# A change to a kernel

A Trainium2 kernel in Tile for eight cores. Each change is traced through the code before it is run; then its result is given, and at the end why.

## The inputs

From the reference program:

~~~python
D_MODEL = 1024
BATCH = 1
SEQ = 512
DEPTH = 2
GRID_W = 64
CTX_LEN = 256
D_MIX = D_MODEL
N_GROUPS_MIX = 4
GROUP_W = D_MIX // N_GROUPS_MIX
D_FF = 4 * D_MODEL
NORM_EPS = 1e-6
GN_EPS = 1e-5
CONV_K = 31
CONV_NORM_GROUPS = 4
RW_HEAD = 64
RW_HEADS = GROUP_W // RW_HEAD
RW_DECAY_LORA = 64
RW_A_LORA = 64
RW_GATE_LORA = 128
RW_LNX_EPS = 64e-5
POOL_WINDOWS = (2, 4, 8, 16)
POOL_CH = GROUP_W // len(POOL_WINDOWS)
MLA_HEADS = 4
MLA_NOPE = 64
MLA_ROPE = 32
MLA_V = 64
MLA_Q_RANK = 256
MLA_KV_RANK = 128
ROPE_BASE = 10000.0
Q_BLOCK = 128
N_CONV_IN = 2 * GROUP_W
N_POOL_IN = GROUP_W
N_Q_IN = MLA_Q_RANK
N_RW_IN = 3 * GROUP_W + RW_GATE_LORA + 2 * RW_DECAY_LORA + 2 * RW_A_LORA
N_KV_IN = MLA_KV_RANK + MLA_ROPE
OFF_POOL = N_CONV_IN
OFF_Q = OFF_POOL + N_POOL_IN
OFF_RW = OFF_Q + N_Q_IN
OFF_KV = OFF_RW + N_RW_IN
P_IN = OFF_KV + N_KV_IN
RW_R = 0
RW_K = GROUP_W
RW_V = 2 * GROUP_W
RW_G = 3 * GROUP_W
RW_W = RW_G + RW_GATE_LORA
RW_A = RW_W + 2 * RW_DECAY_LORA
~~~

The reference program's inputs, by name, type and shape, before any split over the cores:

~~~text
x: bfloat16 [1, 512, 1024]
c: bfloat16 [1, 1024]
ctx: bfloat16 [1, 256, 1024]
c_ctx: bfloat16 [1024]
ada_w: bfloat16 [2, 1024, 6144]
ada_b: bfloat16 [2, 6144]
norm1_g: bfloat16 [2, 1024]
norm2_g: bfloat16 [2, 1024]
w_in: bfloat16 [2, 1024, 2336]
w_out: bfloat16 [2, 1024, 1024]
conv_dw: bfloat16 [2, 31, 256]
conv_db: bfloat16 [2, 256]
conv_gn_g: bfloat16 [2, 256]
conv_gn_b: bfloat16 [2, 256]
conv_pw: bfloat16 [2, 256, 256]
pool_w: bfloat16 [2, 4, 64, 64]
pool_scale: bfloat16 [2, 256]
rw_mu_prev: bfloat16 [2, 1152]
rw_mu_next: bfloat16 [2, 1152]
rw_w0: bfloat16 [2, 2, 256]
rw_w2: bfloat16 [2, 2, 64, 256]
rw_a0: bfloat16 [2, 2, 256]
rw_a2: bfloat16 [2, 2, 64, 256]
rw_g2: bfloat16 [2, 128, 256]
rw_kk: bfloat16 [2, 256]
rw_ka: bfloat16 [2, 256]
rw_rk: bfloat16 [2, 4, 64]
rw_lnx_g: bfloat16 [2, 256]
rw_lnx_b: bfloat16 [2, 256]
mla_qn_g: bfloat16 [2, 256]
mla_wuq: bfloat16 [2, 256, 384]
mla_kvn_g: bfloat16 [2, 128]
mla_wukv: bfloat16 [2, 128, 512]
mlp_w1: bfloat16 [2, 1024, 4096]
mlp_w2: bfloat16 [2, 4096, 1024]
final_g: bfloat16 [1024]
~~~

## The kernel

This version passes the check below. Parts that the changes do not touch are left out, as marked.

~~~python
import contextlib
import numpy as np
import ml_dtypes
import concourse.bass as bass
from concourse import mybir
F = mybir.ActivationFunctionType
A = mybir.AluOpType
AX = mybir.AxisListType
BF = mybir.dt.bfloat16
F32 = mybir.dt.float32
G8 = [list(range(8))]
ALL8 = ("core_a", "core_b", "hbm")
HD = ("core_a", "core_b")
CDEC = 0.5 * float(np.exp(-0.5))
def input_shard_spec():
    return {
        "x": (None, ALL8, None),
        "ctx": (None, ALL8, None),
        "ada_w": (None, None, ALL8),
        "ada_b": (None, ALL8),
        "mlp_w1": (None, None, ALL8),
        "mlp_w2": (None, ALL8, None),
# ... lines 23 to 30 left out
def host_tables():
# ... lines 32 to 45 left out
        pos = np.arange(64)
# ... lines 47 to 64 left out
    return cb.astype(ml_dtypes.bfloat16), cf
def bc(ap, axis, n):
    a = ap.unsqueeze(axis)
    shp = list(a.shape)
    shp[axis] = n
    return a.broadcast_to(shp)
def kernel(tc, ins, outs):
    nc = tc.nc
    V, S, P, T, DQ = nc.vector, nc.scalar, nc.gpsimd, nc.tensor, nc.sync
# ... lines 74 to 79 left out
    QS = [slice(0, 64), slice(64, 128)]
    MAN = {mybir.EngineType.PE, mybir.EngineType.DVE, mybir.EngineType.Activation, mybir.EngineType.Pool}
    SYNC = mybir.DependencyInfo(mybir.DependencyClass.Sync, mybir.DependencyReason.DATA)
    hd64 = (pid // 2) * 64
    d64 = (pid % 2) * 64
    with tc.sbuf_pool(name="sb", bufs=1) as sb, tc.psum_pool(name="pA", bufs=4) as pA, \
            tc.psum_pool(name="pB", bufs=2) as pB, tc.psum_pool(name="pC", bufs=2) as pC:
        def st(name, shape, dt=BF, tag=None):
            return sb.tile(list(shape), dt, name=name, tag=tag or name)
        def pa(dt=F32):
            return pA.tile([128, 512 if dt == F32 else 1024], dt, tag="a", name="psa")
        def pb(dt=F32):
            return pB.tile([128, 512 if dt == F32 else 1024], dt, tag="b", name="psb")
        def pc(dt=F32):
            return pC.tile([128, 512 if dt == F32 else 1024], dt, tag="c", name="psc")
        def mm(out, lhsT, rhs, start=True, stop=True):
            return T.matmul(out, lhsT, rhs, start=start, stop=stop, skip_group_check=True)
        def tr(out, in_, ident):
            return T.transpose(out, in_, ident)
        def act(out, in_, f, **k):
            return S.activation(out, in_, f, **k)
        def tt(out, a, b, op, eng=None):
            return (eng or V).tensor_tensor(out=out, in0=a, in1=b, op=op)
        def ts(out, a, s1, s2, op0, op1=A.bypass, eng=None):
            return (eng or V).tensor_scalar(out, a, s1, s2, op0, op1)
        def stt(out, a, s, b, op0, op1):
            return V.scalar_tensor_tensor(out=out, in0=a, scalar=s, in1=b, op0=op0, op1=op1)
        def exchange(pairs):
            with tc.collective(replica_groups=G8, shared_outs=[o for o, _, _ in pairs], sems=1) as cc:
                (recv,) = cc.sems
                inc = 0
                for o, i, k in pairs:
                    inc += cc.remote_dma_broadcast_einops(o, i, remote_sem=recv, **k)
                cc.wait_inc(recv, inc, acquire=[o for o, _, _ in pairs])
        cin = st("cin", [16, 128])
        DQ.dma_start(out=cin[0:8, :], in_=ins["c"][0].rearrange("(k p) -> k p", p=128))
        S.dma_start(out=cin[8:16, :], in_=ins["c_ctx"][:].rearrange("(k p) -> k p", p=128))
        ident = st("ident", [128, 128])
        S.dma_start(out=ident[:], in_=id_d[:, :])
        r128 = lambda ap: ap.rearrange("l (k p) -> k l p", p=128)
        RA = st("prowA", [32, 2, 128])
# ... lines 121 to 124 left out
        S.dma_start(out=RA[16:22], in_=r128(ins["ada_b"]))
        S.dma_start(out=RA[0:8], in_=r128(ins["norm1_g"]))
        S.dma_start(out=RA[8:16], in_=r128(ins["norm2_g"]))
# ... lines 128 to 133 left out
        P.dma_start(out=cb[:], in_=cb_d[bass.ds(pid, 1)].rearrange("a p f -> (a p) f"))
        cf = st("cf", [128, 259], F32)
        P.dma_start(out=cf[:], in_=cf_d[bass.ds(pid, 1)].rearrange("a p f -> (a p) f"))
        TRI = cb[:, 0:128]
        mQA = cb[:, 128:256]
        mUR = cb[:, 256:384]
        mINC = cb[:, 320:384]
        mUo = cb[:, 384:448]
# ... lines 142 to 144 left out
        cosT = cf[0:96, 2:34]
        sinT = cf[0:96, 34:66]
# ... lines 147 to 186 left out
        SEG = ((0, 0, 64), (1, 64, 96))
        def load_params():
            R = st("prow", [85, 2, 128])
# ... lines 190 to 200 left out
            SW = {}
# ... lines 202 to 227 left out
        def load_poolw():
            for g in range(4):
                o = 64 * (g % 2)
                DQ.dma_start(out=SW["poolw"][o:o + 64, :, g // 2, o:o + 64], in_=ins["pool_w"][:, g].rearrange("l p c -> p l c"))
        def conv_diags(l, eng):
            cvd = st("cvd", [128, 62, 64])
            for j in range(0, 62, 16):
                n = min(16, 62 - j)
                tt(cvd[:, j:j + n, :], bc(I2, 1, n), bc(pars[:, l, j:j + n], 2, 64), A.mult, eng=eng)
            return cvd
        def load_in(l, dep=None):
            W = {}
            wi = ins["w_in"][l].rearrange("(k p) c -> p k c", p=128)
            W["rwg"] = st("w_rwg", [128, 8, 1152])
            for k in range(0, 8, 2):
                later(dep, W["rwg"][:, k:k + 2, :], wi[:, k:k + 2, 1024:2176])
            W["qkv"] = st("w_qkv", [128, 8, 416])
            later(dep, W["qkv"][:, :, 0:256], wi[:, :, 768:1024])
            later(dep, W["qkv"][:, :, 256:416], wi[:, :, 2176:2336])
            for nm in ("w2d", "a2d", "w0", "poolw"):
                W[nm] = SW[nm][:, l]
            return W
        def load_cp(l, W):
            wi = ins["w_in"][l].rearrange("(k p) c -> p k c", p=128)
            W["cp"] = st("w_cp", [128, 8, 768], tag="big2")
            for k in range(0, 8, 4):
                DQ.dma_start(out=W["cp"][:, k:k + 4, :], in_=wi[:, k:k + 4, 0:768])
        def later(dep, out, in_):
            d = DQ.dma_start(out=out, in_=in_)
            if dep is not None:
                tc.add_manual_dep(d.ins, dep.ins.name, SYNC, reason="weights behind the exchange")
        def load_mix(l, W, dep):
            W["wukv"] = st("wukv", [128, 512])
            later(dep, W["wukv"][:], ins["mla_wukv"][l])
            W["wuq"] = st("wuq", [128, 2, 384])
            later(dep, W["wuq"][:], ins["mla_wuq"][l].rearrange("(k p) c -> p k c", p=128))
            W["g2"] = st("g2", [128, 256])
            later(dep, W["g2"][:], ins["rw_g2"][l])
            W["pw"] = st("pw", [128, 2, 256])
            later(dep, W["pw"][:], ins["conv_pw"][l].rearrange("(k p) c -> p k c", p=128))
        def load_out(l, W, dep):
            W["out"] = st("w_out", [128, 8, 1024])
            wo = ins["w_out"][l].rearrange("(k p) c -> p k c", p=128)
            for k in range(0, 8, 2):
                later(dep, W["out"][:, k:k + 2, :], wo[:, k:k + 2, :])
        def load_mlp(l, W, dep):
            W["w1"] = st("w1", [128, 8, 512])
            w1 = ins["mlp_w1"][l].rearrange("(k p) c -> p k c", p=128)
            W["w2"] = st("w2", [128, 4, 1024])
            w2 = ins["mlp_w2"][l].rearrange("(k p) c -> p k c", p=128)
            for k in range(2):
                later(dep, W["w1"][:, 4 * k:4 * k + 4, :], w1[:, 4 * k:4 * k + 4, :])
            for k in range(2):
                later(dep, W["w2"][:, 2 * k:2 * k + 2, :], w2[:, 2 * k:2 * k + 2, :])
        def ada(l):
# ... lines 283 to 300 left out
            return m6, gm
        def rms_rep(n, pool=pa):
            sq = st("sq", [128, 8, 96])
            act(sq[:, :, 0:n], x[:, :, 0:n], F.Square)
# ... lines 305 to 316 left out
        def norm_mod(dst, pieces, gmi, m6, jb, n, done, lo=None):
# ... lines 318 to 322 left out
            R = rms_rep(n)
# ... lines 324 to 336 left out
            return last
        def resid(po, m0, nm, a0, pc, m6, jg):
            tmp = st("rtmp", [128, 8, 64], F32, tag="hid")
            for s, a, b in pc:
                t = tmp[:, 0:nm, 0:b - a]
                xs = x[:, m0:m0 + nm, a:b]
                tt(t, po[:, :, a - a0:b - a0], bc(m6[:, jg, m0:m0 + nm, s], 2, b - a), A.mult)
                last = tt(xs, xs, t, A.add)
            return last
        def layer(l, W, m6, gm, hooks):
            NT = 96 if l == 0 else 64
            HT = NT // 2
# ... lines 349 to 351 left out
            NB = 3 if l == 0 else 2
# ... lines 353 to 358 left out
            wwa = wr[:, :, 896:1152].rearrange("p k (a d c) -> p k d a c", a=2, d=2)
            def fm(ps, j, w):
                for k in range(8):
                    wk = w(k)
                    if len(wk.shape) == 2:
                        mm(ps[:, 96 * j:96 * j + 96], wk, h[:, k, :], start=(k == 0), stop=(k == 7))
                    else:
                        for a in range(2):
                            mm(ps[64 * a:64 * a + 64, 96 * j:96 * j + 96], wk[:, a], h[:, k, :], start=(k == 0), stop=(k == 7))
# ... lines 368 to 396 left out
            with (tc.issue_after(hooks["prev"].ins) if hooks["prev"] else contextlib.nullcontext()):
                dgs = []
                for g in range(3):
                    M = 128
# ... lines 401 to 404 left out
                    for s, col in ((0, muc(g, 0)[0:M]), (1, c0[0:M]), (2, muc(g, 1)[0:M])):
                        if g == 2:
                            ts(dg[:, s, :], I2, col, hmask, A.mult, A.mult)
                        else:
                            ts(dg[:, s, :], I2, col, None, A.mult)
                    dgs.append(dg)
            ss2 = st("ss2", [96, 2], F32)
            scr = st("scr", [96, 256], tag="kkr")
            act(scr[:], pq[0:96, 0:256], F.Square, accum_out=ss2[:, 0:1])
            scr2 = st("scr2", [96, 128], tag="sqk")
            act(scr2[:], pq[0:96, 256:384], F.Square, accum_out=ss2[:, 1:2])
            ssv = st("ssv", [96, 2], F32)
            ts(ssv[:, 0:1], ss2[:, 0:1], 1.0 / 256, 1e-6, A.mult, A.add)
            ts(ssv[:, 1:2], ss2[:, 1:2], 1.0 / 128, 1e-6, A.mult, A.add)
            rs2 = st("rs2", [96, 2], F32)
            tt(rs2[:], ssv[:], mhalf[0:96, 0:2], A.pow, eng=P)
            def rope(dst, src, nh, n, tmpname):
                t1 = st(tmpname + "a", [96, nh, 32], F32)
                t2 = st(tmpname + "b", [96, nh, 32], F32)
                tt(t1[0:n], src, bc(cosT[0:n], 1, nh), A.mult)
                for a in range(2):
                    for j in range(2):
                        o, q_ = 16 * a + 8 * j, 16 * a + 8 * (1 - j)
                        tt(t2[0:n, :, o:o + 8], src[:, :, q_:q_ + 8], bc(sinT[0:n, o:o + 8], 1, nh), A.mult)
                tt(dst, t1[0:n], t2[0:n], A.add)
            def stack(dst, src, lo_at):
                hi = [j for j in range(3) if j != lo_at]
                for j in hi:
                    V.tensor_copy(dst[:, :, j, :], src)
                tt(dst[:, :, lo_at, :], src, dst[:, :, hi[0], :], A.subtract)
            kv = {}
            def kv_thread():
                krf = st("krf", [96, 1, 32], F32)
                rope(krf[:], pq[0:96, 384:416].unsqueeze(1), 1, 96, "kr")
                kst = st("kst", [96, 1, 3, 32])
                stack(kst[:], krf[:], 2)
                yield
                qkn = st("qkn", [96, 384], F32)
                ts(qkn[:, 0:256], pq[0:96, 0:256], rs2[:, 0:1], None, A.mult)
                ts(qkn[:, 256:384], pq[0:96, 256:384], rs2[:, 1:2], None, A.mult)
                pt = pb()
                for i in range(3):
                    tr(pt[:, 96 * i:96 * i + 96], qkn[:, 128 * i:128 * i + 128], identf[0:96, 0:96])
                QN = st("QN", [128, 3, 2, 96])
                yield
                qg = st("qg", [128, 3, 96], F32, tag="s2")
                tt(qg[:], pt[:, 0:288].rearrange("p (i t) -> p i t", t=96), bc(par[:, 70:73], 2, 96), A.mult)
                S.copy(QN[:, :, 0, :], qg[:])
                tt(QN[:, :, 1, :], qg[:], QN[:, :, 0, :], A.subtract)
                yield
                pt = pb(BF)
                tr(pt[0:96, 0:96], kst[:, 0].rearrange("p a c -> p (a c)"), ident[0:96, 0:96])
                tr(pt[0:96, 128:256], QN[:, 2, 0, :], ident[:])
                krm = st("krm", [96, 96])
                S.copy(krm[:], pt[0:96, 0:96])
                ctm = st("ctm", [96, 128])
                S.copy(ctm[:], pt[0:96, 128:256])
                yield
                ckv = st("ckv", [128, 8, 2, 96])
                ckt = st("ckt", [96, 8, 128])
                krT = st("krT", [96, 8, 96])
                exchange([(ckv[:], QN[:, 2], dict(repeat="R p a t -> S p R a t")),
                          (krT[:], krm[:], dict(repeat="R p t -> S p R t")),
                          (ckt[:], ctm[:], dict(repeat="R p t -> S p R t"))])
                kv["t"] = QN, ckv, ckt, krT
            def own_thread():
                tcg = st("tcg", [128, 192], F32)
                act(tcg[:], p3_[:, 192:384], F.Tanh, scale=0.5)
                stt(own[:, 0:2, :].rearrange("p a t -> p (a t)"), tcg[:], 1.0, p3_[:, 0:192], A.add, A.mult)
                yield
                p4_ = pc()
                for a in range(2):
                    fm(p4_, a, lambda k: W["cp"][:, k, 512 + 128 * a:640 + 128 * a])
                fm(p4_, 2, lambda k: wr[:, k, 768:896])
                S.copy(own[:, 2:5, :].rearrange("p a t -> p (a t)"), p4_[:, 0:288])
                exchange([(Eall[:, 1:9], own[:], dict(repeat="R p f t -> S p R f t"))])
            def groupnorm(src_ps, eps, nm):
                s6 = st(nm + "s6", [96, 4, 6], F32)
                mv = st(nm + "mv", [96, 4, 2], F32)
# ... lines 484 to 495 left out
            def local_thread():
                u5 = st("u5", [128, 5, 3, 62])
                def nslot(s, a):
                    return Eall[:, bass.ds(pid + s, 1), :, a:a + 15].rearrange("p o f t -> p (o f) t")
# ... lines 500 to 583 left out
                for m in range(2):
                    pcv = pc()
                    for a in range(2):
                        mm(pcv[:, 0:NT], W["pw"][:, a, 128 * m:128 * m + 128], scv[:, a, 0:NT], start=(a == 0), stop=(a == 1))
                    S.copy(ycv[:, m, 0:NT], pcv[:, 0:NT])
                yd["ycv"], yd["ypl"], yd["gate"] = ycv, ypl, gate
            def att_thread():
                QN, ckv, ckt, krT = kv["t"]
                sc = 96.0 ** -0.5
                wq4 = W["wuq"][:].rearrange("p k (h c) -> p k h c", h=4)
                wkv4 = W["wukv"][:].rearrange("p (h two v) -> p h two v", h=4, two=2)
                pt = pb(BF)
                for hh in range(4):
                    o = 64 * (hh % 2)
                    tr(pt[o:o + 64, 128 * (hh // 2):128 * (hh // 2) + 128], wkv4[:, hh, 0, :], ident[:])
                wukT = st("wukT", [128, 2, 128])
                S.copy(wukT[:].rearrange("p a c -> p (a c)"), pt[:, 0:256])
                def hilo(dst, ps):
                    S.copy(dst[0], ps)
                    tt(dst[1], ps, dst[0], A.subtract)
                yield
                pqn = pb()
                for hh in range(4):
                    o = 64 * (hh % 2)
                    n_ = 0
                    for k in range(2):
                        for a in range(2):
                            mm(pqn[o:o + 64, 96 * (hh // 2):96 * (hh // 2) + NT], wq4[:, k, hh, 0:64], QN[:, k, a, 0:NT], start=(n_ == 0), stop=(n_ == 3))
                            n_ += 1
                qn2 = st("qn2", [128, 2, 2, 96])
                hilo((qn2[:, 0, :, 0:NT], qn2[:, 1, :, 0:NT]), pqn[:, 0:192].rearrange("p (a t) -> p a t", t=96)[:, :, 0:NT])
                yield
                qab = st("qab", [128, 2, 4, 96])
                for e in range(2):
                    if e:
                        yield
                    pqa = pb()
                    q = slice(64 * e, 64 * e + 64)
                    for hp in range(2):
                        for a in range(2):
# ... lines 624 to 626 left out
                yield
                pqr = pb()
                n_ = 0
                for k in range(2):
                    for a in range(2):
                        mm(pqr[0:NT, 0:128], QN[:, k, a, 0:NT], wq4[:, k, :, 64:96], start=(n_ == 0), stop=(n_ == 3))
                        n_ += 1
                qrf = st("qrf", [96, 4, 32], F32)
                rope(qrf[0:NT], pqr[0:NT, 0:128].rearrange("p (h c) -> p h c", h=4), 4, NT, "qr")
                yield
                qst = st("qst", [96, 4, 3, 32])
                stack(qst[0:NT], qrf[0:NT], 1)
                pt = pb(BF)
                for hh in range(4):
                    tr(pt[0:96, 96 * hh:96 * hh + NT], qst[0:NT, hh].rearrange("p a c -> p (a c)"), ident[0:NT, 0:NT])
                qrT = st("qrT", [96, 4, 96])
                V.tensor_copy(qrT[:, :, 0:NT], pt[0:96, 0:384].rearrange("p (h t) -> p h t", t=96)[:, :, 0:NT])
                PT = st("PT", [96, 8, 384], tag="hid")
                NP = 384 if l == 0 else 256
                def score(dst, n_, hh, t0, t1, r0, r1, k0, k1):
                    a, b = ((qab[:, 0, hh, t0:t1], ckv[:, r0:r1, 0, k0:k1]), (qab[:, 1, hh, t0:t1], ckv[:, r0:r1, 0, k0:k1]),
                            (qab[:, 0, hh, t0:t1], ckv[:, r0:r1, 1, k0:k1]), (qrT[:, hh, t0:t1], krT[:, r0:r1, k0:k1]))[n_]
                    return mm(dst, a, b, start=(n_ == 0), stop=(n_ == 3))
                def softmax(parts, name, pr):
                    mx = st("mx" + name, [128, 3], F32)
                    sm = st("sm" + name, [128, 3], F32)
                    for i, (ps, d) in enumerate(parts):
                        V.tensor_reduce(mx[:, i:i + 1], ps, AX.X, A.max)
                    if len(parts) == 2:
                        tt(mx[:, 0:1], mx[:, 0:1], mx[:, 1:2], A.max)
                    ts(mx[:, 2:3], mx[:, 0:1], -sc, None, A.mult)
                    for i, (ps, d) in enumerate(parts):
                        act(d, ps.rearrange("p (r t) -> p r t", r=d.shape[1]), F.Exp, scale=sc, bias=mx[:, 2:3], accum_out=sm[:, i:i + 1])
                    if len(parts) == 2:
                        tt(sm[:, 0:1], sm[:, 0:1], sm[:, 1:2], A.add)
                    V.reciprocal(sm[:, 2:3], sm[:, 0:1])
                    return sm[:, 2:3]
                def flip(pr, o):
                    pt = pb(BF)
                    for r in range(8):
                        tr(pt[0:96, 128 * r:128 * r + 128], pr[:, r, :], ident[:])
                    V.tensor_copy(PT[:, :, o:o + 128], pt[0:96, :].rearrange("p (r t) -> p r t", r=8))
                yield
                inv = {}
                for hp in range(2):
                    s1, s2 = pb(), pb()
                    for s_, r_ in ((s1, 0), (s2, 4)):
                        for e in range(2):
                            for n_ in range(4):
                                first = score(s_[64 * e:64 * e + 64, 0:384], n_, 2 * hp + e, 0, 64, r_, r_ + 4, 0, 96)
                                if hp == e == r_ == n_ == 0:
                                    hooks["gathered"](first)
                                if n_ == 1:
                                    yield
                        yield
                    pr = sb.tile([128, 8, 96], BF, name="pr", tag="pr", bufs=2)
                    inv[hp] = softmax([(s1[:, 0:384], pr[:, 0:4, :]), (s2[:, 0:384], pr[:, 4:8, :])], f"l{hp}", pr)
                    yield
                    flip(pr, 128 * hp)
                    yield
                if l == 0:
                    s1 = pb()
                    for hh in range(4):
                        for n_ in range(4):
                            score(s1[32 * hh:32 * hh + 32, 0:256], n_, hh, 64, 96, 0, 8, 64, 96)
                    yield
                    prc = sb.tile([128, 8, 96], BF, name="pr", tag="pr", bufs=2)
                    P.memset(prc[:], 0.0)
                    inv[2] = softmax([(s1[:, 0:256], prc[:, :, 64:96])], "c", prc)
                    yield
                    flip(prc, 256)
                yield
                pol = pb()
                for r in range(8):
                    mm(pol[:, 0:NP], ckt[:, r, :], PT[:, r, 0:NP], start=(r == 0), stop=(r == 7))
                ol = st("ol", [128, 384])
                S.copy(ol[:, 0:NP], pol[:, 0:NP])
                yield
                yat = st("yat", [128, 2, 96])
# ... lines 706 to 731 left out
            def runs(r, g, o, n):
                if o + 128 * n <= 771:
                    return pb3[r, g, o:o + 128 * n].rearrange("q (i u) -> q i u", u=128)[:, :, 0:64]
                return pb3[r, g, o - 64:o - 64 + 128 * n].rearrange("q (i u) -> q i u", u=128)[:, :, 64:128]
            def shift2(g):
                z = [pa(), pa()]
                for i0, n, o in ((0, 2, 0), (2, 4, 257)):
                    for t in range(3):
                        for p in range(2):
                            for r in range(2):
                                mm(z[r][QS[p], 64 * i0:64 * i0 + 64 * n], dgs[g][QS[r], t, :], runs(QS[r], g, o + 64 * p + t, n), start=(t == 0), stop=(t == 2))
                return z
# ... lines 744 to 746 left out
            BV = st("BV", [128, 12, 64])
# ... lines 748 to 800 left out
            EC = st("EC", [64, 6, 2], F32)
            ECf = st("ECf", [64, 12], F32)
            ECb = st("ECb", [64, 12], F32)
            YB = st("YB", [64, 2, 12, 64])
            threads = dict(kv=kv_thread(), own=own_thread(), loc=local_thread(), att=att_thread(), val=value_thread())
            def fill(nm, n=1):
                for _ in range(n):
                    if next(threads[nm], 0) == 0:
                        return
            def drain():
                for _ in range(64):
                    fill("att")
                    fill("loc")
            fill("kv", 2)
            fill("own")
            zw, za = shift2(0)
            fill("kv")
            th = st("th", [128, 384])
            act(th[:], zw[:, 0:384], F.Tanh)
            zal = st("zal", [128, 384])
            V.tensor_copy(zal[:], za[:, 0:384])
            zr, zk = shift2(1)
            fill("own")
            zks = st("zks", [128, 384])
            S.copy(zks[:], zk[:, 0:384])
            pw_ = pa()
            mm(pw_[:, 0:384], ones_r[:], bc(W["w0"], 1, 6), start=True, stop=False)
            for i in range(6):
                for q in QS:
                    mm(pw_[q, 64 * i:64 * i + 64], th[q, 64 * i:64 * i + 64], W["w2d"][q], start=False, stop=True)
            fill("kv")
            pal = pa()
            for q in QS:
                mm(pal[q, 0:384], W["a2d"][q], zal[q, :])
            sg = st("sgw", [128, 384])
            act(sg[:], pw_[:, 0:384], F.Tanh, scale=0.5)
            kkr = st("kkr", [128, 384])
            ts(kkr[:], zks[:], hdc(0), None, A.mult)
# ... lines 839 to 841 left out
            act(tha[:], pal[:, 0:384], F.Tanh, scale=0.5, bias=a0h[:])
            zrs = st("zrs", [128, 384], tag="Uo")
            S.copy(zrs[:], zr[:, 0:384])
            lw = st("lw", [128, 6, 64])
            ts(lw[:].rearrange("p i k -> p (i k)"), sg[:], -CDEC, -CDEC, A.mult, A.add)
            ssk = pa()
            for i in range(6):
                for q in QS:
# ... lines 850 to 852 left out
            for hh in range(2):
                pl = pa()
                for i in range(3):
                    for q in QS:
                        mm(pl[q, 128 * i:128 * i + 128], lw[q, 3 * hh + i, :], TRI[q, :])
                plv = pl[:, 0:384].rearrange("p (i c) -> p i c", c=128)
                act(Ein[:, 3 * hh:3 * hh + 3, :], plv[:, :, 0:64], F.Exp, scale=-1.0)
                act(Eis[:, 3 * hh:3 * hh + 3, :], plv, F.Exp)
            av = st("av", [128, 384], tag="sgw")
            ts(av[:], tha[:], 0.5, 0.5, A.mult, A.add)
            uv = st("uv", [128, 384], tag="th")
            ts(uv[:], av[:], hdc(1), hka[:, 0:1], A.mult, A.add)
            kd = st("kd", [128, 384])
            tt(kd[:], zks[:], uv[:], A.mult)
            t1 = st("t1", [128, 384], tag="zal")
            tt(t1[:], kkr[:], av[:], A.mult)
            D2 = st("D2", [128, 6], F32)
            ts(D2[:], ssk[:, 0:6], 1e-24, None, A.max)
            V.reciprocal(D2[:], D2[:])
            dD = st("dD", [128, 6, 64])
            tt(dD[:], bc(I2, 1, 6), bc(D2[:], 2, 64), A.mult)
            pD = pa()
            for q in QS:
                mm(pD[q, 0:384], ones64[q, :], dD[q].rearrange("p i t -> p (i t)"))
            fill("val", 1)
            kkn = st("kkn", [128, 384])
            tt(kkn[:], kkr[:], pD[:, 0:384], A.mult)
            AR = st("AR", [128, 6, 2, 64])
            BK = st("BK", [128, 6, 2, 64])
            At = AR[:, :, 0, :]
            Rt = AR[:, :, 1, :]
            rkd = st("rkd", [128, 384])
            tt(rkd[:], zrs[:], kd[:], A.mult, eng=P)
            def mmp(f, lhsT, rhs, i0=0, n=6):
                ps = pa()
                w = rhs(0, QS[0]).shape[-1]
                for i in range(i0, i0 + n):
                    for q in QS:
                        mm(ps[q, w * (i - i0):w * (i - i0) + w], lhsT(i, q), rhs(i, q))
                return ps[:, 0:w * n].rearrange("p (i t) -> p i t", t=w)
            sel = lambda t: (lambda i, q: t[q, i, :])
            flat2 = lambda t: (lambda i, q: t[q, i].rearrange("p a t -> p (a t)"))
            Q = st("Q0", [128, 6, 64])
            U = st("U0", [128, 6, 64])
            Uo = st("Uo", [128, 6, 64])
            AA = st("AA", [128, 6, 128])
            Z = st("Z0", [128, 6, 128])
            M1 = st("M1", [128, 6, 64])
            pus, pvs = [], []
            for hh in range(2):
                sl = slice(3 * hh, 3 * hh + 3)
                tt(BK[:, sl, 0, :], v3(t1)[:, sl], Ein[:, sl], A.mult)
                tt(At[:, sl], v3(kkn)[:, sl], Eis[:, sl, 64:128], A.mult)
                tt(BK[:, sl, 1, :], v3(kd)[:, sl], Ein[:, sl], A.mult)
                tt(Rt[:, sl], v3(zrs)[:, sl], Eis[:, sl, 0:64], A.mult)
                pvs.append(mmp(0, lambda i, q: AR[q, i, 0, :], flat2(BK), 3 * hh, 3))
                pus.append(mmp(0, lambda i, q: BK[q, i, 0, :], flat2(AR), 3 * hh, 3))
            fill("val")
            for hh in range(2):
                sl = slice(3 * hh, 3 * hh + 3)
                tt(Q[:, sl, :], pvs[hh][:, :, 0:64], bc(mQA[:, 0:64], 1, 3), A.mult)
                tt(U[:, sl, :], pus[hh][:, :, 0:64], bc(mUR[:, 0:64], 1, 3), A.mult)
                S.copy(AA[:, sl, 64:128], pvs[hh][:, :, 64:128])
                S.copy(Z[:, sl, 0:64], pus[hh][:, :, 64:128])
            tt(M1[:], Q[:], bc(I2, 1, 6), A.add)
            for hh in range(2):
                sl = slice(3 * hh, 3 * hh + 3)
                tt(Uo[:, sl, :], pus[hh][:, :, 0:64], bc(mUo, 1, 3), A.mult)
            tt(Z[:, :, 0:64], Z[:, :, 0:64], bc(mINC, 1, 6), A.mult, eng=P)
            tt(AA[:, :, 64:128], AA[:, :, 64:128], bc(mQA[:, 64:128], 1, 6), A.mult, eng=P)
            def ev(name, ps, eng, add=None):
                t = st(name, [128, 6, 64], tag=dict(N1="U0", NT1="Q0", N2="U2", NT2="Q2", NT4="U4", M2="tha", M3="kkr").get(name, name))
                if add is not None:
                    tt(t[:], ps, add[:], A.add)
                elif eng is S:
                    S.copy(t[:], ps)
                else:
                    V.tensor_copy(t[:], ps)
                return t
            def zstep(lhsT, Zi, name, neg=False):
                Zn = st(name, [128, 6, 128], tag=dict(Z2="Z0").get(name, name))
                for hh in range(2):
                    sl = slice(3 * hh, 3 * hh + 3)
                    pz = mmp(0, sel(lhsT), sel(Zi), 3 * hh, 3)
                    if neg:
                        stt(Zn[:, sl, :], Zi[:, sl, :], -1.0, pz, A.mult, A.subtract)
                    else:
                        tt(Zn[:, sl, :], pz, Zi[:, sl, :], A.add)
                return Zn
            pu, pv = mmp(0, sel(Q), sel(U)), mmp(0, sel(U), sel(Q))
            U2, Q2 = ev("U2", pu, S), ev("Q2", pv, V)
            pT = pa(BF)
            for i in range(6):
                for q in QS:
                    tr(pT[q, 64 * i:64 * i + 64], BK[q, i, 0, :], ident[q, q])
                    tr(pT[q, 384 + 64 * i:448 + 64 * i], AR[q, i, 0, :], ident[q, q])
            S.copy(Z[:, :, 64:128], pT[:, 0:384].rearrange("p (i t) -> p i t", t=64))
            S.copy(AA[:, :, 0:64], pT[:, 384:768].rearrange("p (i t) -> p i t", t=64))
            pu, pv = mmp(0, sel(Q2), sel(U2)), mmp(0, sel(U2), sel(M1))
            U4, M2 = ev("U4", pu, S), ev("M2", pv, V, M1)
            fill("kv", 2)
            fill("val", 1)
            M3 = ev("M3", mmp(0, sel(U4), sel(M2)), V, M2)
            fill("att", 1)
            pn, pnt = mmp(0, sel(M3), sel(Uo)), mmp(0, sel(Uo), sel(M3))
            N, NT_ = ev("N1", pn, S), ev("NT1", pnt, V)
            Z1 = st("Z1", [128, 6, 128])
            for hh in range(2):
                pz = mmp(0, sel(M3), sel(Z), 3 * hh, 3)
                (S.copy if hh else V.tensor_copy)(Z1[:, 3 * hh:3 * hh + 3, :], pz)
            pn, pnt = mmp(0, sel(NT_), sel(N)), mmp(0, sel(N), sel(NT_))
            N2, NT2 = ev("N2", pn, S), ev("NT2", pnt, S)
            Z2 = zstep(NT_, Z1, "Z2")
            fill("val", 2)
            fill("att", 1)
            NT4 = ev("NT4", mmp(0, sel(N2), sel(NT2)), S)
            fill("val", 2)
            fill("att", 1)
            Z3 = zstep(NT2, Z2, "Z1")
            fill("val", 4)
            fill("att", 1)
            Z = zstep(NT4, Z3, "Z2", neg=True)
            fill("att", 1)
            Wt = st("Wt", [128, 12, 128])
            Wv = Wt[:].rearrange("q (g i p) t -> q g i p t", p=2, g=2)
            for g in range(2):
                pws = [pa(), pa()]
                for ii in range(3):
                    for p in range(2):
                        mm(pws[p][:, 128 * ii:128 * ii + 128], ident[:], base[:, 6 * g + 2 * ii + p, :], start=(ii == 0), stop=False)
                for ii in range(3):
                    for p in range(2):
                        mm(pws[p][:, 128 * ii:128 * ii + 128], AA[QS[p], 3 * g + ii, :], Z[QS[p], 3 * g + ii, :], start=False, stop=True)
                V.tensor_copy(Wv[:, g, :, 0, :], pws[0][:, 0:384].rearrange("q (i t) -> q i t", t=128))
                S.copy(Wv[:, g, :, 1, :], pws[1][:, 0:384].rearrange("q (i t) -> q i t", t=128))
            P.memset(SVf[0:64, 0, :], 0.0)
            P.memset(SVb[0:64, 3, :], 0.0)
            of = list(range(12))
            ob = [3, 2, 1, 0] + list(range(11, 3, -1))
            pys = [pa(), pa()]
            begun = set()
            def y_part(c, lhsT, rhs):
                b = c // 6
                mm(pys[b][0:64, 64 * (c % 6):64 * (c % 6) + 64], lhsT, rhs, start=(b not in begun), stop=True)
                begun.add(b)
            for n in range(12):
                cf_, cb_ = of[n], ob[n]
                if n < 11:
                    pf, pbk = pa(), pa()
                    mm(pf[0:64, 0:64], Wt[:, cf_, 64:128], SVf[:, cf_, :])
                    ts(SVf[0:64, of[n + 1], :], pf[0:64, 0:64], ECf[:, cf_:cf_ + 1], None, A.mult)
                    mm(pbk[0:64, 0:64], Wt[:, cb_, 64:128], SVb[:, cb_, :])
                    act(SVb[0:64, ob[n + 1], :], pbk[0:64, 0:64], F.Copy, scale=ECb[:, cb_:cb_ + 1])
                y_part(cf_, SVf[:, cf_, :], Wt[:, cf_, 0:64])
                y_part(cb_, SVb[0:64, cb_, :], Wt[0:64, cb_, 0:64])
                if n < 11:
                    fill("loc" if n < 8 else "att", 1)
            S.copy(YB[:, 0, 0:6, :].rearrange("p c t -> p (c t)"), pys[0][0:64, 0:384])
            V.tensor_copy(YB[:, 0, 6:12, :].rearrange("p c t -> p (c t)"), pys[1][0:64, 0:384])
            YR = st("YR", [64, 8, 2, 96])
            prs = [(YR[:, :, a, 0:64], YB[:, a, 4:12, :], dict(rearrange="R v S t -> S v R t")) for a in range(2)]
            if l == 0:
                prs += [(YR[:, :, a, 64:96], YB[:, a, 0:4, :].rearrange("v c (u t) -> v (c u) t", t=32),
                         dict(rearrange="R v S t -> S v R t")) for a in range(2)]
            exchange(prs)
            drain()
            ms_.__exit__(None, None, None)
            yrp = pa()
            for hh in range(4):
                for d in range(2):
                    mm(yrp[0:NT, 64 * hh:64 * hh + 64], YR[:, 2 * hh + d, 0, 0:NT], I2[0:64, :], start=(d == 0), stop=(d == 1))
            xhr = groupnorm(yrp[0:NT, 0:256], 64e-5, "rg_")
            pbs = pa()
            for hh in range(4):
                for d in range(2):
                    mm(pbs[64 * (hh % 2):64 * (hh % 2) + 64, 96 * (hh // 2):96 * (hh // 2) + NT], I2[0:64, :], YR[:, 2 * hh + d, 1, 0:NT], start=(d == 0), stop=(d == 1))
            pt = pa(BF)
            for a in range(2):
                tr(pt[:, 96 * a:96 * a + NT], xhr[0:NT, 128 * a:128 * a + 128], ident[0:NT, 0:NT])
            yrw = st("yrw", [128, 2, 96])
            yrt = st("yrt", [128, 2, 96], F32)
            for a in range(2):
                act(yrt[:, a, 0:NT], pt[:, 96 * a:96 * a + NT], F.Identity, scale=par[:, 73 + a:74 + a], bias=par[:, 75 + a:76 + a])
                tt(yrt[:, a, 0:NT], yrt[:, a, 0:NT], pbs[:, 96 * a:96 * a + NT], A.add)
            tt(yrw[:, :, 0:NT], yrt[:, :, 0:NT], yd["gate"][:, :, 0:NT], A.mult)
            ycv, ypl, yat = yd["ycv"], yd["ypl"], yd["yat"]
            hooks["mixed"]()
            nm = 512 // NT if l else 4
            for m0 in range(0, 8, nm):
                po = pa()
                for m in range(m0, m0 + nm):
                    o = po[:, NT * (m - m0):NT * (m - m0) + NT]
                    ms = slice(128 * m, 128 * m + 128)
                    for n_, (k, src) in enumerate(((0, ycv), (1, ycv), (4, ypl), (5, ypl), (6, yat), (7, yat), (2, yrw), (3, yrw))):
                        mm(o, W["out"][:, k, ms], src[:, k % 2, 0:NT], start=(n_ == 0), stop=(n_ == 7))
                resid(po[:, 0:nm * NT].rearrange("p (m t) -> p m t", t=NT), m0, nm, 0, [sg for sg in SEG if sg[1] < NT], m6, 2)
            PCS = [[(0, 0, 48)], [(0, 48, 64), (1, 64, 96)]] if l == 0 else [[(0, 0, 32)], [(0, 32, 64)]]
            h2 = [st(f"h2_{c}", [128, 8, HT], tag=("kkn", "zks")[c]) for c in range(2)]
            NP8 = 64 * HT
            blk = [hflat[:, NP8 * c:NP8 * c + NP8].rearrange("p (r k t) -> p r k t", r=8, k=8) for c in range(2)]
            def send(c):
                exchange([(blk[c], h2[c][:], dict(repeat="R p k t -> S p R k t"))])
            n2last = norm_mod(lambda a, b: h2[a // HT][:, :, a % HT:a % HT + b - a], PCS, gm[:, 1], m6, 3, NT, send)
            hooks["normed2"](n2last)
            NC = 8 * HT
            hid = st("hid", [128, 4, 2, 8, HT])
            for c in range(2):
                for m in range(4):
                    ph = pa()
                    for k in range(8):
                        first = mm(ph[:, 0:NC], W["w1"][:, k, 128 * m:128 * m + 128], blk[c][:, :, k, :], start=(k == 0), stop=(k == 7))
                        if c == m == k == 0:
                            hooks["gathered2"](first)
                    rl = sb.tile([128, 384], BF, name="rl", tag="rl", bufs=3)
# ... lines 1067 to 1093 left out
        def normed0(inst):
            with tc.issue_after(inst.ins):
                hk0["cvd"] = conv_diags(0, V)
        def gathered0(inst):
            load_out(0, W0, inst)
            aw1["t"] = st("ada_w", [128, 8, 768], tag="big2")
            src = ins["ada_w"][1].rearrange("(k p) c -> p k c", p=128)
            for m in range(3):
                later(inst, aw1["t"][:, :, 256 * m:256 * m + 256], src[:, :, 256 * m:256 * m + 256])
            load_mlp(0, W0, inst)
            nx["W"] = load_in(1, inst)
        def mixed0():
            nx["mod"] = ada(1)
        def gathered2_0(inst):
            load_mix(1, nx["W"], inst)
            load_out(1, nx["W"], inst)
        def normed2_0(inst):
            with tc.issue_after(inst.ins):
                hk1["cvd"] = conv_diags(1, V)
# ... lines 1113 to 1118 left out
        R = rms_rep(64)
# ... lines 1120 to 1133 left out
~~~

## The check

Each version is built for the chip and then run in the instruction-level simulator with its race detector on. The run must end, and the outputs must be finite and agree with the reference within bounds. A version can fail by a data race, a semaphore race, a deadlock, NaN or inf, wrong values, a read of memory that it has not written, or a refusal by the build. The simulator fills memory that was never written with NaN and refuses most reads of bytes that still belong to an earlier tile. Tile gives a tile its slot at its first write; tiles of one tag take their slots in the order in which the code first writes them, while other ready work may be reordered; a deadlock over slots is found when the kernel is built.

## Change 1, to the kernel above

~~~diff
--- before.py
+++ after.py
@@ -418,20 +418,20 @@
             ts(ssv[:, 1:2], ss2[:, 1:2], 1.0 / 128, 1e-6, A.mult, A.add)
             rs2 = st("rs2", [96, 2], F32)
             tt(rs2[:], ssv[:], mhalf[0:96, 0:2], A.pow, eng=P)
-            def rope(dst, src, nh, n, tmpname):
+            def rope(dst, src, nh, n, tmpname, eng=V):
                 t1 = st(tmpname + "a", [96, nh, 32], F32)
                 t2 = st(tmpname + "b", [96, nh, 32], F32)
-                tt(t1[0:n], src, bc(cosT[0:n], 1, nh), A.mult)
+                tt(t1[0:n], src, bc(cosT[0:n], 1, nh), A.mult, eng=eng)
                 for a in range(2):
                     for j in range(2):
                         o, q_ = 16 * a + 8 * j, 16 * a + 8 * (1 - j)
-                        tt(t2[0:n, :, o:o + 8], src[:, :, q_:q_ + 8], bc(sinT[0:n, o:o + 8], 1, nh), A.mult)
-                tt(dst, t1[0:n], t2[0:n], A.add)
-            def stack(dst, src, lo_at):
+                        tt(t2[0:n, :, o:o + 8], src[:, :, q_:q_ + 8], bc(sinT[0:n, o:o + 8], 1, nh), A.mult, eng=eng)
+                tt(dst, t1[0:n], t2[0:n], A.add, eng=eng)
+            def stack(dst, src, lo_at, eng=V):
                 hi = [j for j in range(3) if j != lo_at]
                 for j in hi:
-                    V.tensor_copy(dst[:, :, j, :], src)
-                tt(dst[:, :, lo_at, :], src, dst[:, :, hi[0], :], A.subtract)
+                    eng.tensor_copy(dst[:, :, j, :], src)
+                tt(dst[:, :, lo_at, :], src, dst[:, :, hi[0], :], A.subtract, eng=eng)
             kv = {}
             def kv_thread():
                 krf = st("krf", [96, 1, 32], F32)
@@ -450,7 +450,7 @@
                 qg = st("qg", [128, 3, 96], F32, tag="s2")
                 tt(qg[:], pt[:, 0:288].rearrange("p (i t) -> p i t", t=96), bc(par[:, 70:73], 2, 96), A.mult)
                 S.copy(QN[:, :, 0, :], qg[:])
-                tt(QN[:, :, 1, :], qg[:], QN[:, :, 0, :], A.subtract)
+                tt(QN[:, :, 1, :], qg[:], QN[:, :, 0, :], A.subtract, eng=P)
                 yield
                 pt = pb(BF)
                 tr(pt[0:96, 0:96], kst[:, 0].rearrange("p a c -> p (a c)"), ident[0:96, 0:96])
@@ -599,8 +599,10 @@
                 wukT = st("wukT", [128, 2, 128])
                 S.copy(wukT[:].rearrange("p a c -> p (a c)"), pt[:, 0:256])
                 def hilo(dst, ps):
-                    S.copy(dst[0], ps)
-                    tt(dst[1], ps, dst[0], A.subtract)
+                    f = st("hlf", [128, 2, 96], F32, tag="tcg")
+                    S.copy(f[:, :, 0:NT], ps)
+                    S.copy(dst[0], f[:, :, 0:NT])
+                    tt(dst[1], f[:, :, 0:NT], dst[0], A.subtract, eng=P)
                 yield
                 pqn = pb()
                 for hh in range(4):
@@ -632,10 +634,12 @@
                         mm(pqr[0:NT, 0:128], QN[:, k, a, 0:NT], wq4[:, k, :, 64:96], start=(n_ == 0), stop=(n_ == 3))
                         n_ += 1
                 qrf = st("qrf", [96, 4, 32], F32)
-                rope(qrf[0:NT], pqr[0:NT, 0:128].rearrange("p (h c) -> p h c", h=4), 4, NT, "qr")
+                qrs = st("qrs", [96, 4, 32], F32, tag="sq")
+                S.copy(qrs[0:NT], pqr[0:NT, 0:128].rearrange("p (h c) -> p h c", h=4))
+                rope(qrf[0:NT], qrs[0:NT], 4, NT, "qr", P)
                 yield
                 qst = st("qst", [96, 4, 3, 32])
-                stack(qst[0:NT], qrf[0:NT], 1)
+                stack(qst[0:NT], qrf[0:NT], 1, P)
                 pt = pb(BF)
                 for hh in range(4):
                     tr(pt[0:96, 96 * hh:96 * hh + NT], qst[0:NT, hh].rearrange("p a c -> p (a c)"), ident[0:NT, 0:NT])
@@ -671,14 +675,13 @@
                 for hp in range(2):
                     s1, s2 = pb(), pb()
                     for s_, r_ in ((s1, 0), (s2, 4)):
-                        for e in range(2):
-                            for n_ in range(4):
+                        for n_ in range(4):
+                            for e in range(2):
                                 first = score(s_[64 * e:64 * e + 64, 0:384], n_, 2 * hp + e, 0, 64, r_, r_ + 4, 0, 96)
                                 if hp == e == r_ == n_ == 0:
                                     hooks["gathered"](first)
-                                if n_ == 1:
-                                    yield
-                        yield
+                            if n_ % 2:
+                                yield
                     pr = sb.tile([128, 8, 96], BF, name="pr", tag="pr", bufs=2)
                     inv[hp] = softmax([(s1[:, 0:384], pr[:, 0:4, :]), (s2[:, 0:384], pr[:, 4:8, :])], f"l{hp}", pr)
                     yield
@@ -687,7 +690,9 @@
                 if l == 0:
                     s1 = pb()
                     for hh in range(4):
-                        for n_ in range(4):
+                        pass
+                    for n_ in range(4):
+                        for hh in range(4):
                             score(s1[32 * hh:32 * hh + 32, 0:256], n_, hh, 64, 96, 0, 8, 64, 96)
                     yield
                     prc = sb.tile([128, 8, 96], BF, name="pr", tag="pr", bufs=2)
@@ -820,15 +825,14 @@
             zal = st("zal", [128, 384])
             V.tensor_copy(zal[:], za[:, 0:384])
             zr, zk = shift2(1)
-            fill("own")
             zks = st("zks", [128, 384])
             S.copy(zks[:], zk[:, 0:384])
+            fill("kv")
             pw_ = pa()
             mm(pw_[:, 0:384], ones_r[:], bc(W["w0"], 1, 6), start=True, stop=False)
             for i in range(6):
                 for q in QS:
                     mm(pw_[q, 64 * i:64 * i + 64], th[q, 64 * i:64 * i + 64], W["w2d"][q], start=False, stop=True)
-            fill("kv")
             pal = pa()
             for q in QS:
                 mm(pal[q, 0:384], W["a2d"][q], zal[q, :])
@@ -858,6 +862,8 @@
                 plv = pl[:, 0:384].rearrange("p (i c) -> p i c", c=128)
                 act(Ein[:, 3 * hh:3 * hh + 3, :], plv[:, :, 0:64], F.Exp, scale=-1.0)
                 act(Eis[:, 3 * hh:3 * hh + 3, :], plv, F.Exp)
+            fill("kv", 2)
+            fill("own")
             av = st("av", [128, 384], tag="sgw")
             ts(av[:], tha[:], 0.5, 0.5, A.mult, A.add)
             uv = st("uv", [128, 384], tag="th")
@@ -874,7 +880,7 @@
             pD = pa()
             for q in QS:
                 mm(pD[q, 0:384], ones64[q, :], dD[q].rearrange("p i t -> p (i t)"))
-            fill("val", 1)
+            fill("att", 2)
             kkn = st("kkn", [128, 384])
             tt(kkn[:], kkr[:], pD[:, 0:384], A.mult)
             AR = st("AR", [128, 6, 2, 64])
@@ -907,18 +913,17 @@
                 tt(Rt[:, sl], v3(zrs)[:, sl], Eis[:, sl, 0:64], A.mult)
                 pvs.append(mmp(0, lambda i, q: AR[q, i, 0, :], flat2(BK), 3 * hh, 3))
                 pus.append(mmp(0, lambda i, q: BK[q, i, 0, :], flat2(AR), 3 * hh, 3))
-            fill("val")
+            zraw = st("zraw", [128, 6, 128], tag="Z1")
             for hh in range(2):
                 sl = slice(3 * hh, 3 * hh + 3)
                 tt(Q[:, sl, :], pvs[hh][:, :, 0:64], bc(mQA[:, 0:64], 1, 3), A.mult)
                 tt(U[:, sl, :], pus[hh][:, :, 0:64], bc(mUR[:, 0:64], 1, 3), A.mult)
                 S.copy(AA[:, sl, 64:128], pvs[hh][:, :, 64:128])
-                S.copy(Z[:, sl, 0:64], pus[hh][:, :, 64:128])
+                S.copy(zraw[:, sl, :], pus[hh])
+            fill("att", 1)
             tt(M1[:], Q[:], bc(I2, 1, 6), A.add)
-            for hh in range(2):
-                sl = slice(3 * hh, 3 * hh + 3)
-                tt(Uo[:, sl, :], pus[hh][:, :, 0:64], bc(mUo, 1, 3), A.mult)
-            tt(Z[:, :, 0:64], Z[:, :, 0:64], bc(mINC, 1, 6), A.mult, eng=P)
+            tt(Uo[:], zraw[:, :, 0:64], bc(mUo, 1, 6), A.mult, eng=P)
+            tt(Z[:, :, 0:64], zraw[:, :, 64:128], bc(mINC, 1, 6), A.mult, eng=P)
             tt(AA[:, :, 64:128], AA[:, :, 64:128], bc(mQA[:, 64:128], 1, 6), A.mult, eng=P)
             def ev(name, ps, eng, add=None):
                 t = st(name, [128, 6, 64], tag=dict(N1="U0", NT1="Q0", N2="U2", NT2="Q2", NT4="U4", M2="tha", M3="kkr").get(name, name))
@@ -940,8 +945,9 @@
                         tt(Zn[:, sl, :], pz, Zi[:, sl, :], A.add)
                 return Zn
             pu, pv = mmp(0, sel(Q), sel(U)), mmp(0, sel(U), sel(Q))
+            fill("val")
             U2, Q2 = ev("U2", pu, S), ev("Q2", pv, V)
-            pT = pa(BF)
+            pT = pc(BF)
             for i in range(6):
                 for q in QS:
                     tr(pT[q, 64 * i:64 * i + 64], BK[q, i, 0, :], ident[q, q])
@@ -949,37 +955,43 @@
             S.copy(Z[:, :, 64:128], pT[:, 0:384].rearrange("p (i t) -> p i t", t=64))
             S.copy(AA[:, :, 0:64], pT[:, 384:768].rearrange("p (i t) -> p i t", t=64))
             pu, pv = mmp(0, sel(Q2), sel(U2)), mmp(0, sel(U2), sel(M1))
+            fill("val")
             U4, M2 = ev("U4", pu, S), ev("M2", pv, V, M1)
-            fill("kv", 2)
-            fill("val", 1)
             M3 = ev("M3", mmp(0, sel(U4), sel(M2)), V, M2)
-            fill("att", 1)
+            fill("att")
             pn, pnt = mmp(0, sel(M3), sel(Uo)), mmp(0, sel(Uo), sel(M3))
             N, NT_ = ev("N1", pn, S), ev("NT1", pnt, V)
             Z1 = st("Z1", [128, 6, 128])
             for hh in range(2):
                 pz = mmp(0, sel(M3), sel(Z), 3 * hh, 3)
                 (S.copy if hh else V.tensor_copy)(Z1[:, 3 * hh:3 * hh + 3, :], pz)
+            fill("val")
+            fill("att")
             pn, pnt = mmp(0, sel(NT_), sel(N)), mmp(0, sel(N), sel(NT_))
             N2, NT2 = ev("N2", pn, S), ev("NT2", pnt, S)
             Z2 = zstep(NT_, Z1, "Z2")
-            fill("val", 2)
-            fill("att", 1)
+            fill("val")
+            fill("att")
             NT4 = ev("NT4", mmp(0, sel(N2), sel(NT2)), S)
-            fill("val", 2)
-            fill("att", 1)
+            fill("val")
+            fill("att")
             Z3 = zstep(NT2, Z2, "Z1")
             fill("val", 4)
-            fill("att", 1)
+            fill("att")
             Z = zstep(NT4, Z3, "Z2", neg=True)
-            fill("att", 1)
+            fill("val", 9)
+            fill("att")
             Wt = st("Wt", [128, 12, 128])
             Wv = Wt[:].rearrange("q (g i p) t -> q g i p t", p=2, g=2)
+            pwg = []
             for g in range(2):
-                pws = [pa(), pa()]
+                pws = [pc(), pc()] if g else [pa(), pa()]
                 for ii in range(3):
                     for p in range(2):
                         mm(pws[p][:, 128 * ii:128 * ii + 128], ident[:], base[:, 6 * g + 2 * ii + p, :], start=(ii == 0), stop=False)
+                pwg.append(pws)
+            for g in range(2):
+                pws = pwg[g]
                 for ii in range(3):
                     for p in range(2):
                         mm(pws[p][:, 128 * ii:128 * ii + 128], AA[QS[p], 3 * g + ii, :], Z[QS[p], 3 * g + ii, :], start=False, stop=True)
@@ -1006,7 +1018,7 @@
                 y_part(cf_, SVf[:, cf_, :], Wt[:, cf_, 0:64])
                 y_part(cb_, SVb[0:64, cb_, :], Wt[0:64, cb_, 0:64])
                 if n < 11:
-                    fill("loc" if n < 8 else "att", 1)
+                    fill("loc" if n % 2 else "att", 1)
             S.copy(YB[:, 0, 0:6, :].rearrange("p c t -> p (c t)"), pys[0][0:64, 0:384])
             V.tensor_copy(YB[:, 0, 6:12, :].rearrange("p c t -> p (c t)"), pys[1][0:64, 0:384])
             YR = st("YR", [64, 8, 2, 96])
@@ -1016,6 +1028,17 @@
                          dict(rearrange="R v S t -> S v R t")) for a in range(2)]
             exchange(prs)
             drain()
+            ycv, ypl, yat = yd["ycv"], yd["ypl"], yd["yat"]
+            nm = 512 // NT if l else 4
+            pos = []
+            def out_part(po, m0, parts, first):
+                for m in range(m0, m0 + nm):
+                    for k, src in parts:
+                        mm(po[:, NT * (m - m0):NT * (m - m0) + NT], W["out"][:, k, 128 * m:128 * m + 128], src[:, k % 2, 0:NT],
+                           start=(first and m == m0 and k == 0), stop=(k == 3))
+            for m0 in range(0, 8, nm):
+                pos.append(pb())
+                out_part(pos[-1], m0, ((0, ycv), (1, ycv), (4, ypl), (5, ypl), (6, yat), (7, yat)), True)
             ms_.__exit__(None, None, None)
             yrp = pa()
             for hh in range(4):
@@ -1035,17 +1058,10 @@
                 act(yrt[:, a, 0:NT], pt[:, 96 * a:96 * a + NT], F.Identity, scale=par[:, 73 + a:74 + a], bias=par[:, 75 + a:76 + a])
                 tt(yrt[:, a, 0:NT], yrt[:, a, 0:NT], pbs[:, 96 * a:96 * a + NT], A.add)
             tt(yrw[:, :, 0:NT], yrt[:, :, 0:NT], yd["gate"][:, :, 0:NT], A.mult)
-            ycv, ypl, yat = yd["ycv"], yd["ypl"], yd["yat"]
             hooks["mixed"]()
-            nm = 512 // NT if l else 4
-            for m0 in range(0, 8, nm):
-                po = pa()
-                for m in range(m0, m0 + nm):
-                    o = po[:, NT * (m - m0):NT * (m - m0) + NT]
-                    ms = slice(128 * m, 128 * m + 128)
-                    for n_, (k, src) in enumerate(((0, ycv), (1, ycv), (4, ypl), (5, ypl), (6, yat), (7, yat), (2, yrw), (3, yrw))):
-                        mm(o, W["out"][:, k, ms], src[:, k % 2, 0:NT], start=(n_ == 0), stop=(n_ == 7))
-                resid(po[:, 0:nm * NT].rearrange("p (m t) -> p m t", t=NT), m0, nm, 0, [sg for sg in SEG if sg[1] < NT], m6, 2)
+            for i, po in enumerate(pos):
+                out_part(po, nm * i, ((2, yrw), (3, yrw)), False)
+                resid(po[:, 0:nm * NT].rearrange("p (m t) -> p m t", t=NT), nm * i, nm, 0, [sg for sg in SEG if sg[1] < NT], m6, 2)
             PCS = [[(0, 0, 48)], [(0, 48, 64), (1, 64, 96)]] if l == 0 else [[(0, 0, 32)], [(0, 32, 64)]]
             h2 = [st(f"h2_{c}", [128, 8, HT], tag=("kkn", "zks")[c]) for c in range(2)]
             NP8 = 64 * HT
~~~

### Trace

1. Hunks in order.
 - `rope`/`stack` gain `eng`.
 - QN's low half moves to GpSimd.
 - `hilo` stages through `hlf` (tag "tcg").
 - `qrs` (tag "sq") stages `pqr`; rope and stack run on P.
 - Score loops swap `n_` with `e`, and `n_` with `hh` for ctx.
 - The kv, own, att, val and loc fills move.
 - `zraw` (tag "Z1") feeds `Uo` and `Z`.
 - `pT` goes from pool a to c; Wt's `g=1` banks also go to c, with both base matmul groups issued first.
 - The output projection is split: six source blocks go into pb tiles before `ms_.__exit__`, two after.

2. Are the new GpSimd operands legal? The Trainium skill's PSUM page bars GpSimd from PSUM. `qg`, `QN`, `f`, `qrs`, `cosT`, `sinT`, `qrf`, `qst`, `zraw`, `mUo` and `mINC` are all SBUF tiles. The kv call of rope reads `pq` but keeps the default `eng=V`, and its `stack` does too. Every PSUM read that moved is now `S.copy`. The operands are legal.

3. `hlf` is [128,2,96] F32, 768 bytes, and `tcg` is [128,192] F32, also 768. `tcg` is last read by the `stt` in own's first segment, long before att starts. For `qn2`, ps is [128,2,NT]; with NT=64 only 0:64 is written and only 0:64 read. The `hilo` calls for `qab` fall in left-out lines 624 to 626, so their shape is not visible; the printed `pqa` loop covers two `hp` per `e`, which suits two rows.

4. `qrs` holds 512 bytes in tag "sq", whose tile holds 8*96*2 = 1536. In the printed code `sq` belongs to `rms_rep`, and norm2's use comes after att. Rows 0:NT are written by `S.copy` and the same rows are read. No space grows: all three new tiles sit in existing tags of at least their size.

5. Does `att` now start before `kv["t"]` exists? kv has five segments (four yields). The fills are 2, 1, 1, then 2 before `av`: the fifth runs the exchange and sets `kv["t"]`. `fill("att", 2)` comes after `pD`. own's second segment follows kv's exchange, so the two collectives change order, identically on every core, each with its own `recv`. `Eall` is filled before loc first runs, at n=1.

6. When does the gathered hook fire? att segments are S1 wukT, S2 pqn, S3 and S4 qab, S5 pqr, S6 qst, S7 first scores. Fills: 2, 1, then after M3 (S4), after Z1 (S5), after Z2 (S6), after NT4 (S7). The hook now issues `load_in(1)` and the "big2" `ada_w` before val's last fills. `W["cp"]` was last read in the printed lines by own, already issued. If `value_thread` still reads `wr`, that tile's release waits for those reads. `load_out` is ahead of `load_in` on the sync queue, so the early output matmuls do not depend on that wait. value_thread is left out, so no more is claimed.

7. Do swapped scores break accumulation? `e=0` writes partitions 0:64 and `e=1` writes 64:128; each has its own `start` at `n_==0`. The Trainium skill's PSUM page makes the zero region bank × written quadrants, so neither clears the other. For ctx, `hh` writes 32*hh to 32*hh+32, one quadrant each. The hook's test still matches the first score. Two yields per `s_` remain, and drain gives 64 fills. This closes.

8. `zraw`: `pus[hh]` is [128,3,128]; both halves are copied before `Uo` and `Z` read them. `Z1` is written from `mmp(sel(M3), sel(Z))`, which depends on Z and hence on one `zraw` reader. `Uo` is the other reader, and the slot release covers it: P computes it without needing Z1. Rounding before a mask multiply matches the old result if masks are 0/1; in any case the change is one bf16 rounding. `Uo` shares its tag with `zrs`, whose readers `rkd` and `Rt` are earlier.

9. Slots, pool a (4). At the first val fill `pu, pv` hold two. In the passing code val's first segment ran with `pD` held, and the second while pvs and pus held all four. The new order gives the first segment two free banks; a third live tile there would be tight, but the lines are left out. The second again runs with two held, the third with none held. The scan loop uses pys 2 + pf + pbk = 4, as before.

10. Pool c (2): `pT` takes one and is read at once. Wt's `g=1` takes two after `fill("val", 9)`, and loc, a printed pc user, has not started. Its copies are issued before the n loop. In pool b, `s1` is started in S7 and finished in S8; `s2` is first written only in att segments of the scan, after val's fills. kv's pt is gone by then.

11. Does `base` exist when both groups are issued? Only 9 val fills precede it, on top of 9 earlier (1+1+1+1+1+4); the old code had 11 in total, and 18 now. `start=(ii==0)` writes all 128 partitions; the later columns find clear bits and overwrite. The halves with K=64 then add.

12. The output split: `start` is true only at m==m0, k==0. That clears the whole bank over all four quadrants. For m0+1, k=0 finds clear bits and overwrites, k=1,4,5,6,7 add, and 2,3 add later. Layer 0: NT=96, nm=4, two pb tiles of 384 columns. Layer 1: nm=8, one tile of 512 columns, exactly one bank. `nm * i` gives 0 and 4.

13. Do the held pb tiles block anything before they close? Between are `yrp`, `pbs` and `pt`, all from `pa`. `hooks["mixed"]` runs ada(1), left out; its tiles do not feed `out_part` or `resid`, which uses this layer's `m6`. drain precedes the split, so `yd["yat"]` and the rest are set and att's pb tiles have been read.

14. Weighing: nothing on the printed lines fails. The riskiest new access is the split accumulation held in pb across the `yrw` work; `start=(first and m == m0 and k == 0)` with one full-bank clear closes it. Remaining doubt lies in val's unseen bank use beside `pu, pv` and the unseen `hilo` call shapes. The forecast is a pass.

Verdict before the run: it passes the check (chance of passing: 82 in 100).

### Result

The version passed the check.

## Why change 1 passed

A near version was refused by the build:

~~~text
ValueError: Not enough space for pool "sb" with 208 kb per partition, max_allocated=0 in MemoryType.SB. There was 207.8740234375 kb per partition left
Pool allocated at kernel.py:85
~~~

From that version to this one:

~~~diff
--- before.py
+++ after.py
@@ -600,5 +600,5 @@
                 S.copy(wukT[:].rearrange("p a c -> p (a c)"), pt[:, 0:256])
                 def hilo(dst, ps):
-                    f = st("hlf", [128, 2, 96], F32)
+                    f = st("hlf", [128, 2, 96], F32, tag="tcg")
                     S.copy(f[:, :, 0:NT], ps)
                     S.copy(dst[0], f[:, :, 0:NT])
~~~

The tightest place is SBUF space. Pool "sb" has `bufs=1`, so each distinct tag whose tiles pass no `bufs` of their own (`pr` and `rl` do) holds one slot of its own. `hilo` now stages through `hlf`, [128, 2, 96] in F32: 2 × 96 × 4 = 768 bytes per partition. In the near version that tile had no `tag`, and `st` then uses `tag or name`, giving a new tag "hlf" and a new slot. The build refused it: the pool came to "208 kb per partition" against "207.8740234375 kb" left. The only differing line adds `tag="tcg"`. The tile `tcg` is [128, 192] in F32, also 768 bytes, so the shared slot does not grow and the pool is 0.75 KiB smaller. The printed 208 is about 0.13 above the 207.8740234375 left, less than the 0.75 taken off; the pass shows that it fits.

Sharing is also safe in time. `tcg` is last read by the `stt` into `own[:, 0:2, :]`, in own's first segment, issued by the first `fill("own")`, before any att segment. Each `hlf` is written by `S.copy` over `0:NT` and read over `0:NT` only, so stale bytes of `tcg` are never used.

The deciding rule is Tile's own: tiles of one tag share slots sized to the largest. The code's `st` shows which tag each tile takes, and the build message shows that the pool's total was too large.

The trace in hindsight. The forecast was right. Steps 3 and 4 decided it: equal 768 bytes, and "all three new tiles sit in existing tags of at least their size" (768 in 768, 512 in 1536, 1536 in 1536). Step 10 is false in "`s2` is first written only in att segments of the scan": S7 follows NT4, S8 follows Z3, and S9, which starts `s2`, is the `fill("att")` after the last `zstep`, before the scan loop; it still follows `fill("val", 9)`. Steps 3, 6, 9, 11 and 13 rested on left-out lines; step 13 guessed that ada(1) is harmless while two pb tiles are held. The pass settles for the simulator the bank use of val, the `hilo` calls for `qab` and the pb tiles held across ada(1). No run on a chip is shown.

To carry over. When a change adds a staging tile to a pool with `bufs=1` that is nearly full, check whether it carries an existing tag at least as large, and that the earlier tile of that tag has its last reader before the new first write.
